# A change to a kernel

A Trainium2 kernel in raw Bass. Each change is traced through the code before it is run; then its result is given, and at the end why.

## The inputs

From the reference program:

~~~python
D_MODEL = 1024
BATCH = 1
SEQ = 512
DEPTH = 2
RMS_EPS = 1e-6
SSD_D_INNER = D_MODEL
SSD_HEAD_DIM = 64
SSD_HEADS = SSD_D_INNER // SSD_HEAD_DIM
SSD_GROUPS = 2
SSD_HEADS_PER_GROUP = SSD_HEADS // SSD_GROUPS
SSD_STATE = 128
SSD_CONV = 4
SSD_CONV_DIM = SSD_D_INNER + 2 * SSD_GROUPS * SSD_STATE
SSD_CHUNK = 128
SSD_NORM_EPS = 1e-5
RET_HEADS = 4
RET_QK_DIM = D_MODEL // 2
RET_V_DIM = D_MODEL
RET_QK_HEAD = RET_QK_DIM // RET_HEADS
RET_V_HEAD = RET_V_DIM // RET_HEADS
RET_CHUNK = 128
ROPE_BASE = 10000.0
IN_WIDTHS = (SSD_D_INNER, SSD_CONV_DIM, SSD_HEADS, RET_QK_DIM, RET_QK_DIM, RET_V_DIM, RET_V_DIM)
IN_PROJ_DIM = SSD_D_INNER + SSD_CONV_DIM + SSD_HEADS + 2 * RET_QK_DIM + 2 * RET_V_DIM
MIX_WIDTH = SSD_D_INNER + RET_V_DIM
RWKV_HEAD = 64
RWKV_HEADS = D_MODEL // RWKV_HEAD
RWKV_DECAY_LORA = 64
RWKV_A_LORA = 64
RWKV_GATE_LORA = 160
RWKV_LN_EPS = 64e-5
MOE_GROUPS = 4
MOE_EXPERTS_PER_GROUP = 4
MOE_EXPERTS = MOE_GROUPS * MOE_EXPERTS_PER_GROUP
~~~

The reference program's inputs, by name, type and shape:

~~~text
x: float32 [1, 512, 1024]
norm_mix_w: float32 [2, 1024]
norm_ffn_w: float32 [2, 1024]
norm_final_w: float32 [1024]
w_in_e: float32 [1, 1024, 5648]
ssd_conv_w: float32 [1, 4, 1536]
ssd_conv_b: float32 [1, 1536]
ssd_dt_bias: float32 [1, 16]
ssd_a_log: float32 [1, 16]
ssd_d: float32 [1, 16]
ssd_norm_w: float32 [1, 1024]
w_out_e: float32 [1, 2048, 1024]
rw_mu: float32 [1, 6, 1024]
rw_wr: float32 [1, 1024, 1024]
rw_wk: float32 [1, 1024, 1024]
rw_wv: float32 [1, 1024, 1024]
rw_wo: float32 [1, 1024, 1024]
rw_w0: float32 [1, 1024]
rw_w1: float32 [1, 1024, 64]
rw_w2: float32 [1, 64, 1024]
rw_a0: float32 [1, 1024]
rw_a1: float32 [1, 1024, 64]
rw_a2: float32 [1, 64, 1024]
rw_g1: float32 [1, 1024, 160]
rw_g2: float32 [1, 160, 1024]
rw_kk: float32 [1, 1024]
rw_ka: float32 [1, 1024]
rw_rk: float32 [1, 16, 64]
rw_lnx_w: float32 [1, 1024]
rw_lnx_b: float32 [1, 1024]
moe_wg: float32 [2, 1024, 4]
moe_bg: float32 [2, 4]
moe_we: float32 [2, 1024, 16]
moe_be: float32 [2, 16]
moe_w1: float32 [2, 16, 1024, 512]
moe_w3: float32 [2, 16, 1024, 512]
moe_w2: float32 [2, 16, 512, 1024]
~~~

## The kernel

This version passes the check below. Parts that the changes do not touch are left out, as marked.

~~~python
# ... lines 1 to 4 stand in the diff
ALU = mybir.AluOpType
ACT = mybir.ActivationFunctionType
F32 = mybir.dt.float32
I32 = mybir.dt.int32
U32 = mybir.dt.uint32
AX = mybir.AxisListType
P = 128
SEQ, D = 512, 1024
NT = SEQ // P
KD = D // P
HALF = 512
DEPTH = 2
RMS_EPS = 1e-6
S_HEADS, S_HD, S_GROUPS, S_N, S_CONV = 16, 64, 2, 128, 4
S_HPG = S_HEADS // S_GROUPS
XBC_BLOCKS = (D + 2 * S_GROUPS * S_N) // P
XPAD = SEQ + S_CONV - 1
R_HEADS, R_QK, R_V = 4, 128, 256
MOV = 4
# ... lines 24 to 26 left out
GROUPS, EPG = 4, 4
# ... lines 28 to 31 left out
UNIT_LISTS = 2 * EXPERTS + 1
# ... lines 33 to 41 left out
ROUTED = GROUPS + EXPERTS
PADDED = 3 * EPG - 2
# ... lines 44 to 53 left out
PAIRS = ((("x", 0), ("x", HALF)), (("q", 0), ("k", 0)), (("v", 0), ("v", HALF)), (("z", 0), ("z", HALF)), (("g", 0), ("g", HALF)))
# ... lines 55 to 66 left out
def shape_constants():
# ... lines 68 to 70 left out
    upto = (i[:, None] <= i[None, :])
    before = (i[:, None] < i[None, :])
    after = (i[:, None] > i[None, :])
# ... lines 74 to 84 left out
    common = np.concatenate([ident, upto, before, after, same_half, half_sel, visit, np.ones((P, P)), fold, slot_of, row_of, iota16, np.tile(head, (P, 1)), more, expert_step, row_half, -2 * visit - 1], 1).astype(f)
# ... lines 86 to 96 left out
C_IDENT, C_UPTO, C_BEFORE, C_AFTER, C_SAME = (P * n for n in range(5))
# ... lines 98 to 110 left out
L0_RET = 0
L0_QDEC = R_HEADS * P
# ... lines 113 to 118 left out
        self.engine, self.sem, self.n = engine, sem, 0
# ... lines 120 to 136 left out
    def semaphore(self, name):
        self.phase_semaphores.append(self.nc.alloc_semaphore(name))
        return self.phase_semaphores[-1]
# ... lines 140 to 143 left out
def wide(ap, *shape):
    return ap.to_broadcast(list(shape))
# ... lines 146 to 157 left out
class Norm:
    def __init__(self, t, tag, w_col, xn, ut, ms, banks, used=(None,) * NT, ffn=False):
        self.t, self.w_col, self.xn, self.ut, self.ms, self.banks, self.used = t, w_col, xn, ut, ms, banks, used
        self.s_ms, self.s_root, self.s_inv = (t.semaphore(f"{tag}_{n}") for n in ("ms", "root", "inverse"))
# ... lines 162 to 167 left out
    def root(self, act, m):
        act.wait_ge(self.s_ms, m + 1)
        self.t.nc.scalar.activation(self.ms[:, m:m + 1], self.ms[:, m:m + 1], ACT.Sqrt, bias=self.t.eps[:, 0:1]).then_inc(self.s_root, 1)
    def squares(self, act, m, ready, count):
        act.wait_ge(ready, count)
        self.t.nc.scalar.activation(self.xn[:, m, :], self.t.h[:, m, :], ACT.Square, accum_out=self.ms[:, m:m + 1]).then_inc(self.s_ms, 1)
# ... lines 174 to 176 left out
    def inverse(self, dve, m):
        dve.wait_ge(self.s_root, m + 1)
        self.t.nc.vector.reciprocal(self.ms[:, m:m + 1], self.ms[:, m:m + 1]).then_inc(self.s_inv, 1)
    def scale(self, act, m):
        act.wait_ge(self.s_inv, m + 1)
        self.t.nc.scalar.activation(self.xn[:, m, :], self.t.h[:, m, :], ACT.Copy, scale=self.ms[:, m:m + 1]).then_inc(self.s_xn, 1)
# ... lines 183 to 230 left out
class Combine:
    PAIRS = ((0, 1), (3, 4), (5, 6), (7, 2))
    def __init__(self, t, layer, rows):
        self.t, self.rows = t, rows
        sem = lambda n: t.semaphore(f"combine{layer}_{n}")
        self.s_row = [sem(f"row{i}") for i in range(2 * NT)]
        self.s_mask, self.s_masked, self.s_spread, self.s_turned, self.s_kept, self.s_part, self.s_add = (
            sem(n) for n in ("mask", "masked", "spread", "turned", "kept", "last_part", "added"))
# ... lines 239 to 273 left out
        ch.add(nc.vector.scalar_tensor_tensor(out=self.rel[0], in0=self.gone, scalar=float(FAR), in1=self.pos[:, :, :], op0=ALU.mult, op1=ALU.add))
# ... lines 275 to 326 left out
    def done(self, m):
        return 2 * NT + 2 * m + 2
class CombinedNorm:
    def __init__(self, t, c, tag, w_col, xn, ut, layer, rows, w_next):
        self.t, self.w_next = t, w_next.rearrange("(k p) n -> p k n", p=P)
        ms = c.enter_context(t.nc.sbuf_tensor(f"{tag}_ms", [P, NT], F32))
        self.norm = Norm(t, tag, w_col, xn, ut, ms, Combine.PAIRS)
# ... lines 334 to 339 left out
    def vector(self, dve):
        for m in range(NT):
            self.rows.add(dve, m)
            if m:
                self.norm.inverse(dve, m - 1)
        self.norm.inverse(dve, NT - 1)
        for m in range(NT):
            self.norm.evacuate(dve, m)
    def scalar(self, act):
        for m in range(NT):
            self.norm.squares(act, m, self.rows.s_add, self.rows.done(m))
            self.norm.root_of_sum(act, m)
            if m:
                self.norm.scale(act, m - 1)
        self.norm.scale(act, NT - 1)
    def tensor(self, pe):
        for m in range(NT):
            self.norm.transposes(pe, m)
class FirstNorm:
    LOADS = ("w0", "narrow", "w1", "rows", "w2", "layer0", "w3")
    HELD = {"w0": 1, "narrow": NT - 1}
    def __init__(self, t, c, a, xn, ut):
        self.t, self.a = t, a
        ms = c.enter_context(t.nc.sbuf_tensor("mix0_ms", [P, NT], F32))
        self.norm = Norm(t, "mix0", t.col("mix0"), xn, ut, ms, [(2 * m, 2 * m + 1) for m in range(NT)])
        self.root_table = c.enter_context(t.nc.sbuf_tensor("mix0_root_table", [P, 1], F32))
        self.s_eps = t.semaphore("eps_set")
    def sync(self, sp):
# ... lines 368 to 371 left out
        for what in self.LOADS:
# ... lines 373 to 380 left out
            else:
                slot = int(what[1])
                kh, c0 = ((0, 2 * HALF), (1, 2 * HALF), (0, 0), (0, HALF))[slot]
                sp.dma_start(t.ring[slot // 2][:, slot % 2 * HK:(slot % 2 + 1) * HK, :], win[:, kh * HK:(kh + 1) * HK, X0 + c0:X0 + c0 + HALF]
                             ).then_inc(t.s_win[slot], 16)
    def scalar(self, act):
        t, a, norm = self.t, self.a, self.norm
        act.dma_start(t.common[:, :], a["common"]).then_inc(t.s_const, 16)
        act.dma_start(t.cols[:, :], a["cols"]).then_inc(t.s_const, 16)
        act.wait_ge(self.s_eps, 3)
        t.nc.scalar.activation(self.root_table[:, :], t.eps[:, 0:1], ACT.Sqrt)
        for m in range(NT):
            norm.root(act, m)
            norm.scale(act, m)
    def vector(self, dve):
        t, norm = self.t, self.norm
        for i, eps in enumerate((RMS_EPS, 1e-5, LN_EPS)):
            t.nc.vector.memset(t.eps[:, i:i + 1], eps).then_inc(self.s_eps, 1)
        for m in range(NT):
            dve.wait_ge(t.s_x[m], 16)
            norm.mean_square(dve, m)
            norm.inverse(dve, m)
            if m == 2:
                dve.wait_ge(t.s_const, 2 * 16)
                norm.evacuate(dve, 0)
        for m in range(1, NT):
            norm.evacuate(dve, m)
        dve.wait_ge(norm.s_ev, 2 * NT)
    def tensor(self, pe):
        pe.wait_ge(self.t.s_const, 2 * 16)
        for m in range(NT):
            self.norm.transposes(pe, m)
        pe.wait_ge(self.norm.s_ev, 2 * NT)
def in_proj_phase(t, a, xn, xs, ut, s2, s3, s4, parts, xbc, xc, z, g, v, q, k, dt, bt, qr, kr, qt, kt, kd, tmp, a_dt, cum, ecum, ea):
# ... lines 415 to 453 left out
    def result(p, c, half):
        i, j = int(c[0]) - 1, int(c[1]) - 1
        kind, c0 = PAIRS[p][j]
# ... lines 457 to 465 left out
    with ExitStack() as c:
# ... lines 467 to 482 left out
        begin = FirstNorm(t, c, a, xn, ut)
        block = c.enter_context(nc.Block())
        @block.sync
        def _(sp):
            begin.sync(sp)
            def load(p, part):
                i, j = int(part[0]) - 1, int(part[1]) - 1
                kind, c0 = PAIRS[p][j]
# ... lines 491 to 686 left out
        def _(pool):
            for p in range(len(PAIRS)):
                part = {n: slots[slot] for n, slot in place[p].items()}
                def landed(n):
                    pool.wait_ge(t.s_win[place[p][n]], loaded[(p, n)])
                landed("11")
                landed("12")
                nc.gpsimd.tensor_tensor(part["12"], part["12"], part["11"], ALU.subtract).then_inc(s_t, 1)
                landed("22")
                pool.wait_ge(s_t, 4 * p + 1)
                pool.wait_ge(s_pe, made[("prod", p, "P3", 1)])
                nc.gpsimd.tensor_tensor(part["22"], part["22"], part["12"], ALU.subtract).then_inc(s_t, 1)
                pool.wait_ge(s_t, 4 * p + 2)
                pool.wait_ge(s_pe, made[("prod", p, "P1", 1)])
                nc.gpsimd.tensor_tensor(part["11"], part["22"], part["11"], ALU.subtract).then_inc(s_t, 1)
                landed("21")
                pool.wait_ge(s_pe, made[("prod", p, "P2", 1)])
                nc.gpsimd.tensor_tensor(part["21"], part["21"], part["22"], ALU.subtract).then_inc(s_t, 1)
            nc.gpsimd.memset(t.zero[:, :], 0.0)
        @block.vector
        def _(dve):
# ... lines 708 to 720 left out
            def conv(b):
                ch.link(nc.vector.tensor_scalar(xc[:, b, :], xbc[:, b, 0:SEQ], cw[:, b:b + 1], cb[:, b:b + 1],
                                                ALU.mult, ALU.add))
                for j in range(1, S_CONV):
                    w = cw[:, j * XBC_BLOCKS + b:j * XBC_BLOCKS + b + 1]
                    ins = nc.vector.scalar_tensor_tensor(out=xc[:, b, :], in0=xbc[:, b, j:j + SEQ], scalar=w,
# ... lines 727 to 729 left out
                    else:
                        ins.then_inc(s_conv, 1)
# ... lines 732 to 777 left out
            for h in range(R_HEADS):
                hs = slice(h * R_QK, (h + 1) * R_QK)
# ... lines 780 to 783 left out
def rope(nc, chain, t, dst, src, tmp, s_done):
# ... lines 785 to 789 left out
    for m in range(NT):
        c = wide(cos[:, m, :].unsqueeze(1), P, R_HEADS, h)
        s = wide(sin[:, m, :].unsqueeze(1), P, R_HEADS, h)
        x1, x2, y1, y2 = s4[:, m, :, 0:h], s4[:, m, :, h:], d4[:, m, :, 0:h], d4[:, m, :, h:]
        chain.add(nc.vector.tensor_tensor(y1, x1, c, ALU.mult))
        chain.add(nc.vector.tensor_tensor(tmp[:, 0, m], x2, s, ALU.mult))
        chain.add(nc.vector.tensor_tensor(y2, x1, s, ALU.mult))
        chain.add(nc.vector.tensor_tensor(tmp[:, 1, m], x2, c, ALU.mult))
    chain.wait()
    for m in range(NT):
# ... lines 800 to 930 stand in the diff
    LAST = [(prod, half) for prod in ("P1", "P5", "P3", "P2", "P6") for half in range(2)] + [("P7", 0), ("P4", 0), ("P7", 1), ("P4", 1)]
    SOURCES = 2
    TURNED = (6, 7)
    GOES_TO = {"P1": "11", "P5": "22", "P3": "12", "P2": "11", "P6": "12", "P7": "22", "P4": "21"}
    def __init__(self, t, c, a, y, yr, mt, early_sums, late_sums, first):
        self.t, self.y, self.yr, self.mt, self.first = t, y, yr, mt, first
        self.w = a["w_out_e"][0].rearrange("(j k p) n -> j p k n", p=P, k=KD)
        sem = lambda n: t.semaphore(f"wout_{n}")
        self.s_yr, self.s_yr_ev, self.s_scaled, self.s_tr, self.s_ev = sem("yr_turned"), sem("yr_kept"), sem("ssd_scaled"), sem("turned"), sem("kept")
        self.s_pe, self.s_add, self.s_t, self.s_left = sem("product"), sem("added"), sem("weight_sums"), sem("token_sums")
        self.norm = ffn_norm(t, c, 0, [(2 * (m % 2), 2 * (m % 2) + 1) for m in range(NT)], (None, None, 0, 1))
# ... lines 942 to 990 left out
    def product(self, pe, p, prod, half, waits):
        t, nc = self.t, self.t.nc
        a_bank, c_bank, b_bank = self.banks(p, half)
        bank = {"P5": c_bank, "P3": c_bank, "P2": b_bank}.get(prod, a_bank)
# ... lines 995 to 998 left out
        if (p, prod) == (0, "P5"):
            waits["scores"](pe)
# ... lines 1001 to 1018 left out
        t, norm = self.t, self.norm
# ... lines 1020 to 1047 left out
    def scalar(self, act):
        t, norm = self.t, self.norm
        for n in range(KD):
            act.wait_ge(self.s_tr, n + 1)
            t.nc.scalar.activation(self.mt[:, n, :], t.bank[self.TURNED[n % 2]][:, :], ACT.Copy, scale=t.col("ssdn")[:, n:n + 1]).then_inc(self.s_ev, 1)
        for m in range(NT - 1):
            norm.root(act, m)
            norm.scale(act, m)
        norm.squares(act, NT - 1, self.s_add, len(self.added))
        norm.root_of_sum(act, NT - 1)
        norm.copy_parts(act, 0, NT - 1)
        norm.copy_parts(act, NT - 1, NT)
    def token_sums(self, engine, p):
# ... lines 1061 to 1064 left out
        engine.wait_ge(self.s_left, 4 * p + 1)
        owner.tensor_tensor(late_low, late_low, late_high, ALU.add).then_inc(self.s_left, 1)
        engine.wait_ge(self.s_left, 4 * p + 2)
        owner.tensor_tensor(left["P6"], late_low, early_low, ALU.subtract).then_inc(self.s_left, 1)
        engine.wait_ge(self.s_left, 4 * p + 3)
# ... lines 1070 to 1093 left out
        bank = {"P5": c_bank, "P3": c_bank, "P2": b_bank}.get(prod, a_bank)
        i, j = (int(n) - 1 for n in self.GOES_TO[prod])
        dve.wait_ge(self.s_pe, self.made[(p, prod, half)])
        before = {"P2": (p, "P1", half), "P6": (p, "P3", half), "P7": (p, "P5", half)}.get(prod)
# ... lines 1098 to 1107 left out
    def vector(self, dve):
        t, norm = self.t, self.norm
        def squares(m, last):
            dve.wait_ge(self.s_add, self.added[last])
            norm.mean_square(dve, m)
# ... lines 1113 to 1117 left out
        for prod, half in self.LAST:
            self.add(dve, 1, prod, half)
            if prod == "P6":
                squares(half, (1, "P6", half))
                norm.inverse(dve, half)
            if (prod, half) == ("P4", 0):
                squares(2, (1, "P4", 0))
                norm.inverse(dve, 2)
                norm.evacuate(dve, 0)
        for m in range(1, NT):
# ... lines 1128 to 1134 stand in the diff
    nh = NT * S_HEADS
    with ExitStack() as c:
        s_seg = t.semaphore("ssd_segments")
        s_e = t.semaphore("ssd_decays")
        s_cb = t.semaphore("ssd_scores")
        s_cbm = t.semaphore("ssd_scores_masked")
        s_mov = t.semaphore("ssd_steps_spread")
# ... lines 1142 to 1145 left out
        s_y = t.semaphore("ssd_y")
        s_h = t.semaphore("ssd_state")
        s_t = t.semaphore("ssd_y_read")
        s_dve = t.semaphore("ssd_dve")
        s_pool = t.semaphore("ssd_pool")
        s_skip = t.semaphore("ssd_skip")
# ... lines 1152 to 1161 stand in the diff
            def front(u):
                m, gr = steps[u]
                if u >= MOV:
                    pe.wait_ge(s_mov, S_HPG * (u - MOV + 1))
                for i in range(2):
                    if u:
                        pe.wait_ge(s_e, 2 * (u - 1) + i + 1)
                    nc.tensor.matmul(t.bank[i][:, :], t.common[:, C_AFTER:C_AFTER + P], mov[:, u % MOV, i * HALF:(i + 1) * HALF],
                                     start=True, stop=True).then_inc(s_seg, 1)
                if u:
                    pe.wait_ge(s_cbm, u)
# ... lines 1173 to 1179 stand in the diff
                    front(u + 1)
                out.turn_retention(pe, u)
                pe.wait_ge(s_m, u + 1)
# ... lines 1183 to 1185 left out
                for h in range(S_HPG):
                    mm = nc.tensor.matmul(t.bank[5 + u % 2][:, h * S_HD:(h + 1) * S_HD], e[:, u % 2, h, :],
                                          xdt[:, u % 2, h * S_HD:(h + 1) * S_HD], start=True, stop=True)
                if m + 1 < NT:
                    if u:
                        pe.wait_ge(s_h, u)
                    mm = nc.tensor.matmul(t.bank[7][:, :], bt[:, m, gr * P:(gr + 1) * P], xde[:, u % 2, :], start=True, stop=True)
                if m:
                    pe.wait_ge(s_h, u - 1)
                    pe.wait_ge(s_t, u)
                    mm = nc.tensor.matmul(t.bank[3][:, :], xc[:, KD + S_GROUPS + gr, ms], state[:, gr, :], start=True, stop=True)
                mm.then_inc(s_y, 1)
            out.tensor(pe, {"y": lambda pe: pe.wait_ge(s_t, len(steps) - 1), "scores": lambda pe: pe.wait_ge(s_t, len(steps)),
# ... lines 1199 to 1204 stand in the diff
                nc.scalar.activation(y1[:, u % 2, :], y[:, m, gr * w:(gr + 1) * w], ACT.Square, accum_out=ss[:, u:u + 1]).then_inc(s_ms, 1)
            for u, (m, gr) in enumerate(steps):
                if u >= 2:
                    act.wait_ge(s_y, u - 1)
# ... lines 1209 to 1211 left out
                if u + MOV < len(steps):
                    for h in range(S_HPG):
                        col = (u + MOV) * S_HPG + h
                        nc.scalar.activation(mov[:, u % MOV, h * P:(h + 1) * P], t.common[:, C_UPTO:C_UPTO + P], ACT.Copy,
                                             scale=a_dt[:, col:col + 1]).then_inc(s_mov, 1)
# ... lines 1217 to 1219 left out
            for u in range(len(steps) - 2, len(steps)):
                squares(act, u)
            act.wait_ge(s_ms, len(steps))
            nc.scalar.activation(ss[:, :], ss[:, :], ACT.Sqrt, bias=t.eps[:, 1:2], scale=1.0 / w).then_inc(s_rs, 1)
            act.wait_ge(s_rs, 2)
            for u, (m, gr) in enumerate(steps):
                if u % 2:
                    gs = slice(gr * w, (gr + 1) * w)
                    nc.scalar.activation(y[:, m, gs], y[:, m, gs], ACT.Copy, scale=ss[:, u:u + 1]).then_inc(out.s_scaled, 1)
# ... lines 1229 to 1234 stand in the diff
                x = xs[:, m, gr * w:(gr + 1) * w].rearrange("p (h d) -> p h d", h=S_HPG)
                xd = xdt[:, u % 2, :].rearrange("p (h d) -> p h d", h=S_HPG)
                xe = xde[:, u % 2, :].rearrange("p (h d) -> p h d", h=S_HPG)
                if u >= 2:
                    pool.wait_ge(s_y, u - 1)
                dts = dt[:, m, gr * S_HPG:(gr + 1) * S_HPG]
                ch.link(nc.gpsimd.tensor_tensor(xd, x, wide(dts.unsqueeze(2), P, S_HPG, S_HD), ALU.mult))
                nc.gpsimd.tensor_tensor(xe, xd, wide(ecum[:, 2 * nh + c0:2 * nh + c0 + S_HPG].unsqueeze(2), P, S_HPG, S_HD),
                                        ALU.mult).then_inc(s_x, 1)
                if 0 < m < NT - 1:
                    pool.wait_ge(s_h, u - 1)
                    nc.gpsimd.tensor_tensor(decayed[:, gr, :].rearrange("p (h d) -> p h d", h=S_HPG),
                                            state[:, gr, :].rearrange("p (h d) -> p h d", h=S_HPG),
                                            wide(ecum[:, nh + c0:nh + c0 + S_HPG].unsqueeze(2), P, S_HPG, S_HD), ALU.mult).then_inc(s_dec, 1)
                nc.gpsimd.tensor_tensor(x, x, wide(t.row("dskip")[:, gr * S_HPG:(gr + 1) * S_HPG].unsqueeze(2), P, S_HPG, S_HD),
                                        ALU.mult).then_inc(s_skip, 1)
# ... lines 1251 to 1256 stand in the diff
                c0 = m * S_HEADS + gr * S_HPG
                gs = slice(gr * w, (gr + 1) * w)
                yy = y1[:, u % 2, :]
                dve.wait_ge(s_skip, u + 1)
                dve.wait_ge(s_y, u + 1)
                if u >= 2:
                    dve.wait_ge(s_ms, u - 1)
                if m + 1 < NT:
                    if m:
                        dve.wait_ge(s_dec, u - 1)
                        nc.vector.tensor_tensor(state[:, gr, :], decayed[:, gr, :], t.bank[7][:, :], ALU.add).then_inc(s_h, 1)
                    else:
                        nc.vector.tensor_copy(state[:, gr, :], t.bank[7][:, :]).then_inc(s_h, 1)
# ... lines 1270 to 1275 left out
                else:
                    nc.vector.tensor_tensor(yy, xs[:, m, gs], t.bank[5 + u % 2][:, :], ALU.add).then_inc(s_t, 1)
                dve.wait_ge(s_t, u + 1)
                nc.vector.tensor_tensor(y[:, m, gs], yy, z[:, m, gs], ALU.mult).then_inc(s_gate, 1)
            for u in range(len(steps)):
# ... lines 1281 to 1283 left out
                nc.vector.tensor_tensor(cbm[:, u % 2, :], t.bank[2][:, 0:P], t.common[:, C_UPTO:C_UPTO + P], ALU.mult).then_inc(s_cbm, 1)
                dve.wait_ge(s_cbm, u + 1)
                dve.wait_ge(s_e, 2 * (u + 1))
                nc.vector.tensor_tensor(e[:, u % 2], e[:, u % 2], wide(cbm[:, u % 2, :].unsqueeze(1), P, S_HPG, P), ALU.mult).then_inc(s_m, 1)
# ... lines 1288 to 1292 left out
            dve.wait_ge(s_rs, 1)
            nc.vector.reciprocal(ss[:, :], ss[:, :]).then_inc(s_rs, 1)
            dve.wait_ge(s_rs, 2)
            for u, (m, gr) in enumerate(steps):
                if u % 2 == 0:
                    gs = slice(gr * w, (gr + 1) * w)
                    nc.vector.tensor_scalar(y[:, m, gs], y[:, m, gs], ss[:, u:u + 1], None, ALU.mult).then_inc(out.s_scaled, 1)
# ... lines 1300 to 1308 left out
def ffn_norm(t, c, layer, banks, used):
    A = views(t, AT_FFN, [("ut", (KD, SEQ)), ("xn", (NT, D)), ("padded", (NT * ROUTED // EPG * PADDED,)), ("parts", (SEQ,))])
# ... lines 1311 to 1313 left out
def moe(t, a, layer, first, ending):
# ... lines 1315 to 1321 left out
    A = views(t, AT_FFN, [("ut", (KD, SEQ)), ("xn", (NT, D))])
# ... lines 1323 to 1327 left out
    ut, bank = A["ut"], t.bank
# ... lines 1329 to 1331 left out
    with ExitStack() as c:
        sem = lambda n: t.semaphore(f"moe{layer}_{n}")
        s_exp, s_route, s_pick, s_prefix, s_rank = (sem(n) for n in ("exp", "route", "picked", "prefixes", "ranked"))
        s_meta, s_inv, s_free, s_gates = sem("meta"), sem("inverse"), sem("x_free"), sem("gates_done")
# ... lines 1336 to 1344 left out
        s_half, s_y, s_ye, s_st = sem("w2_used"), sem("y"), sem("y_evacuated"), sem("y_stored")
# ... lines 1346 to 1362 left out
        begin, incl = (sb(n, [P, UNIT_LISTS]) for n in ("begin", "incl"))
# ... lines 1364 to 1383 left out
        after = ending(t, c)
        ending_rows = after.rows
        ending_rows.bind(A["ut"], pos, n_all, views(t, AT_ROWS, [("turned", (4, SEQ))])["turned"], b["y"], b["y2"])
        block = c.enter_context(nc.Block())
        halves = t.xrows.rearrange("r (h n) -> (r h) n", h=2)
        large_rows, small_rows = t.xg[0:REGION, :], t.xg[REGION:REGION + MAX_VISITS * SMALL, :]
        before, ones = t.common[:, C_BEFORE:C_BEFORE + P], t.common[:, C_ONES:C_ONES + P]
# ... lines 1391 to 1594 left out
        def _(dve):
# ... lines 1596 to 1608 left out
            bias = t.row(f"mb{layer}").rearrange("p (g e) -> p g e", e=EPG)
# ... lines 1610 to 1847 left out
def rwkv_proj_phase(t, a, ut, xj, sg, lora, weights, sigma, ag, r, k, v, g, kkn, sq, root, tmp, keep, u):
    nc = t.nc
    R, DOWN, UP, G1, K0_, V0_, G2 = (0, 1, 2, 3, 4, 6, 7, 8), 5, 9, 25, 27, 35, 43
# ... lines 1851 to 1859 left out
    up = weights[:, KD * P:KD * P + D]
    gate_down = weights[:, KD * P + D:].rearrange("p (k n) -> p k n", k=KD)
    gate_up = t.ring[0].rearrange("p k n -> p (k n)")[:, 0:2 * D]
    with ExitStack() as c:
        sem = lambda n: t.semaphore(f"rw_{n}")
# ... lines 1865 to 1872 left out
        block = c.enter_context(nc.Block())
# ... lines 1874 to 1876 left out
        def _(sp):
            def half_of(name, half, slot):
                sp.dma_start(t.ring[slot][:, :, :], a[name][0].rearrange("(k p) n -> p k n", p=P)[:, :, half * HALF:(half + 1) * HALF]
                             ).then_inc(s_w[slot], 16)
            sp.dma_start(weights[:, 0:2 * D], a["rw_lora"][0]).then_inc(s_lora, 16)
            sp.dma_start(weights[:, 2 * D:4 * D], a["rw_lora"][1]).then_inc(s_gate, 16)
            for name, half, slot, done in (("rw_wk", 0, 0, R[3] + 1), ("rw_wk", 1, 1, R[7] + 1), ("rw_wv", 0, 0, K0_ + 4), ("rw_wv", 1, 1, K0_ + 8)):
                sp.wait_ge(s_pe, done)
                half_of(name, half, slot)
            sp.wait_ge(s_pe, V0_ + 4)
            sp.dma_start(gate_up, a["rw_g2"]).then_inc(s_w[0], 16)
# ... lines 1888 to 2073 left out
                nc.vector.tensor_scalar(keep["up"], flat(keep["mid"]), LOG_DECAY, None, ALU.mult).then_inc(s_d, 1)
# ... lines 2075 to 2121 left out
        def _(pool):
            ch = Chain(pool, s_pool)
            for b in range(KD):
                pt, pinv = tmp["pt"][:, b % 2, :, 1:], tmp["pinv"][:, b % 2].rearrange("p m n -> p (m n)")
                by_chunk = r[:, b, :].rearrange("p (m n) -> p m n", m=NT)
                pool.wait_ge(s_p, EXPS * (b + 1))
                pool.wait_ge(s_rk, b + 1)
                nc.gpsimd.tensor_tensor(by_chunk, by_chunk, pt, ALU.mult).then_inc(s_out, 1)
                ch.link(nc.gpsimd.tensor_tensor(ag[:, b, :], ag[:, b, :], kkn[:, b, :], ALU.mult))
                nc.gpsimd.tensor_tensor(ag[:, b, :], ag[:, b, :], pinv, ALU.mult).then_inc(s_out, 1)
# ... lines 2132 to 2176 left out
        self.s_step, self.s_c, self.s_sq, self.s_var, self.s_rt, self.s_bv, self.s_y = (
            t.semaphore(f"{tag}_{n}") for n in ("norm", "centred", "squares", "var", "root", "bonus_v", "y_done"))
# ... lines 2179 to 2200 left out
    def scale(self, m):
        nc = self.t.nc
        self.dve.wait_ge(self.s_rt, self.begun(m) + 1)
        self.ch.link(nc.vector.reciprocal(self.var[:, m, :], self.var[:, m, :]))
        self.ch.link(nc.vector.tensor_tensor(self.heads(self.y[:, m, :]), self.heads(self.y[:, m, :]), self.per_head(self.var[:, m, :]), ALU.mult))
# ... lines 2206 to 2214 left out
    def squares(self, pool, m):
        nc, n = self.t.nc, self.begun(m)
        pool.wait_ge(self.s_c, n + 1)
        if n:
            pool.wait_ge(self.s_var, n)
        nc.gpsimd.tensor_tensor(self.sq, self.y[:, m, :], self.y[:, m, :], ALU.mult).then_inc(self.s_sq, 1)
        bonus = self.keep["bonus"][:, m * W_HEADS:(m + 1) * W_HEADS]
        nc.gpsimd.tensor_tensor(self.heads(self.v[:, m, :]), self.heads(self.v[:, m, :]), self.per_head(bonus), ALU.mult).then_inc(self.s_bv, 1)
def rwkv_scan_phase(t, a, sigma, ag, r, k, v, g, btok, ktok, u, state, keep, wo_ring, s_w):
# ... lines 2224 to 2239 left out
    with ExitStack() as c:
        sem = lambda n: t.semaphore(f"scan_{n}")
# ... lines 2242 to 2247 left out
        s_sc, s_sc_e, s_rhs, s_rhs_e, s_sa, s_sa_e = (sem(n) for n in ("scores", "scores_masked", "rhs", "rhs_evacuated", "sa", "sa_evacuated"))
        s_up, s_up_e, s_y, s_y_e, s_st = (sem(n) for n in ("update", "update_added", "y", "y_evacuated", "state"))
        block = c.enter_context(nc.Block())
# ... lines 2251 to 2263 left out
        def _(sp):
            wo = a["rw_wo"][0].rearrange("(k p) n -> p k n", p=P)
            sp.wait_ge(s_x6, 4)
            sp.wait_ge(s_set, 24)
            for i, name in enumerate(("lnw", "lnb")):
                sp.dma_start(u[name], wide(a["lnx"][i:i + 1, :], P, D)).then_inc(s_ln, 16)
            sp.wait_ge(s_up, 2 * (NT - 1))
            sp.dma_start(wo_ring[0], wo[:, :, 0:HALF]).then_inc(s_w[0], 16)
            sp.wait_ge(s_sc, 3 * len(steps) - 1)
            sp.dma_start(wo_ring[1], wo[:, :, HALF:D]).then_inc(s_w[1], 16)
        @block.tensor
        def _(pe):
# ... lines 2276 to 2283 left out
            def scores(it, kind):
                m, p = steps[it]
                ms = slice(m * P, (m + 1) * P)
                _, left, right, _ = KINDS[kind]
                f = 6 * it + 2 * kind
                if f >= 2:
                    pe.wait_ge(s_sc_e, f - 1)
                for j in range(4):
                    for rr in range(2):
                        mm = nc.tensor.matmul(t.bank[5 + (f + rr) % 3][:, j * P:(j + 1) * P], left[half(rr), 4 * p + j, ms],
                                              right[half(rr), 4 * p + j, ms], start=True, stop=True)
                mm.then_inc(s_sc, 1)
# ... lines 2296 to 2569 left out
def rwkv_out_phase(t, a, y, v, g, lnw, lnb, sq, mt, ring, s_w, keep, first):
    nc = t.nc
    LAST = NT - 1
    with ExitStack() as c:
        sem = lambda n: t.semaphore(f"out_{n}")
        s_tr, s_ev, s_pe, s_add = sem("transposed"), sem("evacuated"), sem("product"), sem("added")
        normed = HeadNorm(t, c, "out", y, v, g, lnw, lnb, sq, keep)
        norm = ffn_norm(t, c, 1, [(2 * (m % 2), 1 + 2 * (m % 2)) for m in range(NT)], (None, None, 0, 1))
        block = c.enter_context(nc.Block())
        @block.sync
        def _(sp):
            sp.wait_ge(normed.s_y, 1)
            first.load(sp)
            norm.store(sp, 1)
        @block.gpsimd
        def _(pool):
            normed.squares(pool, LAST)
# ... lines 2587 to 2648 left out
        def _(dve):
            def residual(m):
                for half in range(2):
                    dve.wait_ge(s_pe, 2 * m + half + 1)
                    hs = t.h[:, m, half * HALF:(half + 1) * HALF]
# ... lines 2654 to 2669 left out
def rwkv(t, a):
# ... lines 2671 to 2681 left out
    T = views(t, RING, [("pinv", (2, NT, P)), ("pt", (2, NT, P + 1)), ("x", (3, SEQ))])
# ... lines 2683 to 2694 left out
    state = t.zero.rearrange("p (b n) -> p b n", b=KD)
# ... lines 2696 to 2702 left out
class CombinedFinal:
    def __init__(self, t, c, a, out, w, rows, y):
        sem = lambda n: t.semaphore(f"final_{n}")
        self.t, self.out, self.w, self.y, self.final_w = t, out, w, y, a["final_w"]
        self.s_w, self.s_ms, self.s_root, self.s_inv, self.s_y, self.s_out = (sem(n) for n in ("weight", "ms", "root", "inverse", "y", "out"))
        self.ms = c.enter_context(t.nc.sbuf_tensor("final_ms", [P, NT], F32))
        self.rows = Combine(t, DEPTH - 1, rows)
    def tensor(self, pe):
        pass
# ... lines 2712 to 2717 left out
    def scalar(self, act):
        nc, ms = self.t.nc, self.ms
        for m in range(NT):
            act.wait_ge(self.rows.s_add, self.rows.done(m))
            nc.scalar.activation(self.y[:, m, :], self.t.h[:, m, :], ACT.Square, accum_out=ms[:, m:m + 1]).then_inc(self.s_ms, 1)
            act.wait_ge(self.s_ms, m + 1)
            nc.scalar.activation(ms[:, m:m + 1], ms[:, m:m + 1], ACT.Sqrt, bias=self.t.eps[:, 0:1], scale=1.0 / D).then_inc(self.s_root, 1)
    def vector(self, dve):
        nc, ms = self.t.nc, self.ms
        def finish(m):
            dve.wait_ge(self.s_root, m + 1)
            nc.vector.reciprocal(ms[:, m:m + 1], ms[:, m:m + 1]).then_inc(self.s_inv, 1)
            dve.wait_ge(self.s_inv, m + 1)
            nc.vector.scalar_tensor_tensor(out=self.y[:, m, :], in0=self.t.h[:, m, :], scalar=ms[:, m:m + 1], in1=self.w[:, :], op0=ALU.mult,
                                           op1=ALU.mult).then_inc(self.s_y, 1)
        for m in range(NT):
            self.rows.add(dve, m)
            if m == 0:
                dve.wait_ge(self.s_w, 16)
            else:
                finish(m - 1)
        finish(NT - 1)
# ... lines 2740 to 2757 left out
AT_FFN = 32832
RING = 2 * KD * HALF
def trunk(nc, a, out):
    with ExitStack() as c:
        t = Trunk(nc)
        sb = lambda name, shape, dt=F32: c.enter_context(nc.sbuf_tensor(name, shape, dt))
        t.h = sb("h", [P, NT, D])
        t.cols, t.rows = sb("cols", [P, N_COLS]), sb("rows", [P, N_ROWS])
        t.common, t.l0c = sb("common", [P, C_ALL]), sb("layer0", [P, L0_ALL])
# ... lines 2767 to 2770 left out
        t.eps = sb("eps", [P, 3])
# ... lines 2772 to 2775 left out
        t.bank = [c.enter_context(nc.psum_tensor(f"bank{i}", [P, HALF], F32)) for i in range(8)]
# ... lines 2777 to 2779 left out
        t.s_win = [c.enter_context(nc.semaphore(f"w_in_loaded{i}")) for i in range(4)]
        t.s_wout = [c.enter_context(nc.semaphore(f"w_out_loaded{i}")) for i in range(4)]
        t.s_rows = [c.enter_context(nc.semaphore(f"rows_stored{i}")) for i in range(DEPTH)]
        t.s_x = [c.enter_context(nc.semaphore(f"x_loaded{m}")) for m in range(NT)]
        t.s_const, t.s_more = c.enter_context(nc.semaphore("constants_loaded")), c.enter_context(nc.semaphore("more_constants_loaded"))
        t.s_layer0 = c.enter_context(nc.semaphore("layer0_loaded"))
        t.s_wr = [c.enter_context(nc.semaphore(f"w_r_loaded{i}")) for i in range(2)]
        t.s_clear = c.enter_context(nc.semaphore("slots_cleared"))
# ... lines 2788 to 2791 left out
        A = views(t, at, [("ut", (KD, SEQ)), ("xbc", (XBC_BLOCKS, XPAD)), ("xc", (XBC_BLOCKS, SEQ)), ("z", (NT, D)), ("g", (NT, D)),
# ... lines 2793 to 2802 left out
        R = views(t, at_xbc, [("qr", (NT, HALF)), ("kr", (NT, HALF)), ("kd", (NT, HALF))])
        qt, kt = (A[n].rearrange("p m n -> p (m n)").rearrange("p (h n) -> p h n", h=R_HEADS) for n in "qk")
        xs = views(t, at_xbc, [("xs", (NT, D))])["xs"]
# ... lines 2806 to 2809 left out
        in_proj_phase(t, a, xn, xs, A["ut"], low["s2"], low["s3"], s4, parts, A["xbc"], A["xc"], A["z"], A["g"], A["v"], A["q"], A["k"], A["dt"], A["bt"],
                      R["qr"], R["kr"], qt, kt, R["kd"], tmp, A["a_dt"], A["cum"], A["ecum"], A["ea"])
        T = views(t, at_tmp, [("s", (2, R_HEADS, P))])
        T2 = views(t, RING - 2 * R_HEADS * R_V, [("state", (2, R_HEADS, R_V))])
# ... lines 2814 to 2820 stand in the diff
        mt = views(t, at_z, [("mt", (2 * KD, SEQ))])["mt"]
        token = (HK, SEQ // 2)
        O1 = views(t, at_ut, [("s2", token), ("s3", token), ("s4", token)])
        O2 = views(t, AT_FFN + 2 * KD * SEQ + NT * ROUTED // EPG * PADDED + SEQ, [("s2", token), ("s3", token)])
        O3 = views(t, AT_W2_FREE, [("s4", token)])
# ... lines 2826 to 2832 stand in the diff
        rows0 = views(t, RING, [("rows", (2 * NT, D))])["rows"]
        moe(t, a, 0, first, lambda t, c: CombinedNorm(t, c, "mix1", t.col("mix1"), xn1, ut1, 0, rows0, a["rw_wr"][0]))
        first = rwkv(t, a)
        F = views(t, 0, [("y", (NT, D)), ("free", (NT, D)), ("rows", (2 * NT, D))])
        moe(t, a, 1, first, lambda t, c: CombinedFinal(t, c, a, out, t.zero, F["rows"], F["y"]))
def kernel(**inputs):
    import concourse.bacc as bacc
    from concourse.bass_utils import run_bass_kernel_spmd
# ... lines 2841 to 2846 left out
    common, layer0 = shape_constants()
# ... lines 2848 to 2878 left out
~~~

## The check

Each version is built for the chip and then run in the instruction-level simulator with its race detector on. The run must end, and the outputs must be finite and agree with the reference within bounds. A version can fail by a data race, a semaphore race, a deadlock, NaN or inf, wrong values, a read of memory that it has not written, or a refusal by the build. The simulator fills memory that was never written with NaN and refuses most reads of bytes that still belong to an earlier tile. The race detector takes semaphore waits and drains, with what follows from them, as order. Queue order serves between TensorE's matmuls and transposes, except in the row-tile case below; on another engine it does not order a compute instruction's write after an earlier compute instruction's read, whatever the distance. It also counts as data races, when nothing orders them, two engines on one PSUM bank and 32-partition quadrant, reads included; two matmuls from different row tiles of one tiling mode into one bank and quadrant; and two Pool instructions in which different Q7 cores both read or both write the same 16 partitions, the cores being counted from each operand's start partition. A wait on an engine's compute instruction covers its earlier compute instructions. Most reads of SBUF or PSUM bytes last written under another tensor's name are refused, padding included.

## Change 1, to the kernel above

~~~diff
--- before.py
+++ after.py
@@ -1,4 +1,5 @@
 from contextlib import ExitStack
+from dataclasses import dataclass
 import concourse.bass as bass
 import numpy as np
 from concourse import mybir
@@ -800,131 +801,148 @@
         y1, y2 = d4[:, m, :, 0:h], d4[:, m, :, h:]
         nc.vector.tensor_tensor(y1, y1, tmp[:, 0, m], ALU.subtract).then_inc(s_done, 1)
         nc.vector.tensor_tensor(y2, y2, tmp[:, 1, m], ALU.add).then_inc(s_done, 1)
-def retention_phase(t, qt, kt, kd, v, g, s, state, yraw, y, a_dt, mov):
+@dataclass
+class SimpleEngines:
+    tensor: object
+    scalar: object
+    vector: object
+    gpsimd: object
+    after_products: object
+    banks_read: object
+    steps_spread: object
+    done: object
+def retention(t, c, qt, kt, kd, v, g, s, state, yraw, y, a_dt, mov):
     nc = t.nc
     gamma = [1.0 - 2.0 ** (-5.0 - h) for h in range(R_HEADS)]
-    with ExitStack() as c:
-        s_qk = t.semaphore("ret_scores")
-        s_msk = t.semaphore("ret_masked")
-        s_y = t.semaphore("ret_y")
-        s_up = t.semaphore("ret_update")
-        s_st = t.semaphore("ret_state")
-        s_raw = t.semaphore("ret_raw")
-        s_ms = t.semaphore("ret_ms")
-        s_rt = t.semaphore("ret_root")
-        s_rs = t.semaphore("ret_rs")
-        s_g = t.semaphore("ret_gated")
-        ss = c.enter_context(nc.sbuf_tensor("ret_ss", [P, NT, R_HEADS], F32))
-        block = c.enter_context(nc.Block())
-        @block.tensor
-        def _(pe):
-            def scores(m):
-                ms = slice(m * P, (m + 1) * P)
-                if m >= 2:
-                    pe.wait_ge(s_msk, m - 1)
-                for h in range(R_HEADS):
-                    mm = nc.tensor.matmul(t.bank[m % 2][:, h * P:(h + 1) * P], kt[:, h, ms], qt[:, h, ms], start=True, stop=True)
-                mm.then_inc(s_qk, 1)
-            scores(0)
-            for m in range(NT):
-                if m + 1 < NT:
-                    scores(m + 1)
-                    if m:
-                        pe.wait_ge(s_st, R_HEADS * m)
-                    for h in range(R_HEADS):
-                        mm = nc.tensor.matmul(t.bank[6 + h // 2][:, (h % 2) * R_V:(h % 2 + 1) * R_V], kd[:, m, h * P:(h + 1) * P],
-                                              v[:, m, h * R_V:(h + 1) * R_V], start=True, stop=True)
-                    mm.then_inc(s_up, 1)
-                pe.wait_ge(s_msk, m + 1)
-                if m >= 2:
-                    pe.wait_ge(s_raw, R_HEADS * (m - 1))
+    s_qk = t.semaphore("ret_scores")
+    s_msk = t.semaphore("ret_masked")
+    s_y = t.semaphore("ret_y")
+    s_up = t.semaphore("ret_update")
+    s_st = t.semaphore("ret_state")
+    s_raw = t.semaphore("ret_raw")
+    s_ms = t.semaphore("ret_ms")
+    s_rt = t.semaphore("ret_root")
+    s_rs = t.semaphore("ret_rs")
+    s_g = t.semaphore("ret_gated")
+    s_done = t.semaphore("ret_done")
+    s_spread = t.semaphore("ret_steps_spread")
+    ss = c.enter_context(nc.sbuf_tensor("ret_ss", [P, NT, R_HEADS], F32))
+    def tensor(pe):
+        def scores(m):
+            ms = slice(m * P, (m + 1) * P)
+            if m >= 2:
+                pe.wait_ge(s_msk, m - 1)
+            for h in range(R_HEADS):
+                mm = nc.tensor.matmul(t.bank[m % 2][:, h * P:(h + 1) * P], kt[:, h, ms], qt[:, h, ms], start=True, stop=True)
+            mm.then_inc(s_qk, 1)
+        scores(0)
+        for m in range(NT):
+            if m + 1 < NT:
+                scores(m + 1)
                 if m:
                     pe.wait_ge(s_st, R_HEADS * m)
                 for h in range(R_HEADS):
-                    o = t.bank[2 + 2 * (m % 2) + h // 2][:, (h % 2) * R_V:(h % 2 + 1) * R_V]
-                    mm = nc.tensor.matmul(o, s[:, m % 2, h, :], v[:, m, h * R_V:(h + 1) * R_V], start=True, stop=m == 0)
+                    mm = nc.tensor.matmul(t.bank[6 + h // 2][:, (h % 2) * R_V:(h % 2 + 1) * R_V], kd[:, m, h * P:(h + 1) * P],
+                                          v[:, m, h * R_V:(h + 1) * R_V], start=True, stop=True)
+                mm.then_inc(s_up, 1)
+            pe.wait_ge(s_msk, m + 1)
+            if m >= 2:
+                pe.wait_ge(s_raw, R_HEADS * (m - 1))
+            if m:
+                pe.wait_ge(s_st, R_HEADS * m)
+            for h in range(R_HEADS):
+                o = t.bank[2 + 2 * (m % 2) + h // 2][:, (h % 2) * R_V:(h % 2 + 1) * R_V]
+                mm = nc.tensor.matmul(o, s[:, m % 2, h, :], v[:, m, h * R_V:(h + 1) * R_V], start=True, stop=m == 0)
+                if m:
+                    mm = nc.tensor.matmul(o, qt[:, h, m * P:(m + 1) * P], state[:, (m - 1) % 2, h, :], start=False, stop=True)
+            mm.then_inc(s_y, 1)
+    def scalar(act):
+        def root(act, m):
+            act.wait_ge(s_ms, R_HEADS * (m + 1))
+            nc.scalar.activation(ss[:, m, :], ss[:, m, :], ACT.Sqrt, bias=t.eps[:, 0:1]).then_inc(s_rt, 1)
+        def scale(act, m):
+            act.wait_ge(s_rs, m + 1)
+            act.wait_ge(s_g, m + 1)
+            for h in range(R_HEADS):
+                hs = slice(h * R_V, (h + 1) * R_V)
+                nc.scalar.activation(y[:, m, hs], y[:, m, hs], ACT.Copy, scale=ss[:, m, h:h + 1])
+        for m in range(NT):
+            act.wait_ge(s_y, m + 1)
+            for h in range(R_HEADS):
+                o = t.bank[2 + 2 * (m % 2) + h // 2][:, (h % 2) * R_V:(h % 2 + 1) * R_V]
+                nc.scalar.activation(yraw[:, m, h * R_V:(h + 1) * R_V], o, ACT.Copy,
+                                     scale=t.l0c[:, L0_QDEC + h:L0_QDEC + h + 1]).then_inc(s_raw, 1)
+            if m:
+                root(act, m - 1)
+            if m >= 2:
+                scale(act, m - 2)
+        root(act, NT - 1)
+        scale(act, NT - 2)
+    def gpsimd(pool):
+        upto = wide(t.common[:, C_UPTO:C_UPTO + P].unsqueeze(1), P, S_HPG, P)
+        for u in range(MOV):
+            c0 = u * S_HPG
+            nc.gpsimd.tensor_tensor(mov[:, u, :].rearrange("p (h n) -> p h n", h=S_HPG), upto,
+                                    wide(a_dt[:, c0:c0 + S_HPG].unsqueeze(2), P, S_HPG, P), ALU.mult).then_inc(s_spread, 1)
+        for m in range(NT - 1):
+            pool.wait_ge(s_ms, R_HEADS * (m + 1))
+            nc.gpsimd.tensor_tensor(y[:, m, :], yraw[:, m, :], g[:, m, :], ALU.mult).then_inc(s_g, 1)
+    def vector(dve):
+        table = t.l0c[:, L0_RET:L0_RET + R_HEADS * P].rearrange("p (h n) -> p h n", h=R_HEADS)
+        def squares(m):
+            dve.wait_ge(s_raw, R_HEADS * (m + 1))
+            for h in range(R_HEADS):
+                hs = slice(h * R_V, (h + 1) * R_V)
+                nc.vector.tensor_tensor_reduce(y[:, m, hs], yraw[:, m, hs], yraw[:, m, hs], 1.0 / R_V, 0.0, ALU.mult, ALU.add,
+                                               ss[:, m, h:h + 1]).then_inc(s_ms, 1)
+        def inverse(m):
+            dve.wait_ge(s_rt, m + 1)
+            nc.vector.reciprocal(ss[:, m, :], ss[:, m, :]).then_inc(s_rs, 1)
+        def norm(m):
+            dve.wait_ge(s_rs, m + 1)
+            for h in range(R_HEADS):
+                hs = slice(h * R_V, (h + 1) * R_V)
+                nc.vector.scalar_tensor_tensor(out=y[:, m, hs], in0=yraw[:, m, hs], scalar=ss[:, m, h:h + 1],
+                                               in1=g[:, m, hs], op0=ALU.mult, op1=ALU.mult).then_inc(s_done, 1)
+        for m in range(NT):
+            dve.wait_ge(s_qk, m + 1)
+            if m >= 2:
+                dve.wait_ge(s_y, m - 1)
+            nc.vector.tensor_tensor(s[:, m % 2], t.bank[m % 2][:, :].rearrange("p (h n) -> p h n", h=R_HEADS), table,
+                                    ALU.mult).then_inc(s_msk, 1)
+            if m + 1 < NT:
+                dve.wait_ge(s_up, m + 1)
+                if m:
+                    dve.wait_ge(s_st, R_HEADS * m)
+                if m >= 2:
+                    dve.wait_ge(s_y, m)
+                for h in range(R_HEADS):
+                    up = t.bank[6 + h // 2][:, (h % 2) * R_V:(h % 2 + 1) * R_V]
                     if m:
-                        mm = nc.tensor.matmul(o, qt[:, h, m * P:(m + 1) * P], state[:, (m - 1) % 2, h, :], start=False, stop=True)
-                mm.then_inc(s_y, 1)
-        @block.scalar
-        def _(act):
-            def root(act, m):
-                act.wait_ge(s_ms, R_HEADS * (m + 1))
-                nc.scalar.activation(ss[:, m, :], ss[:, m, :], ACT.Sqrt, bias=t.eps[:, 0:1]).then_inc(s_rt, 1)
-            def scale(act, m):
-                act.wait_ge(s_rs, m + 1)
-                act.wait_ge(s_g, m + 1)
-                for h in range(R_HEADS):
-                    hs = slice(h * R_V, (h + 1) * R_V)
-                    nc.scalar.activation(y[:, m, hs], y[:, m, hs], ACT.Copy, scale=ss[:, m, h:h + 1])
-            for m in range(NT):
-                act.wait_ge(s_y, m + 1)
-                for h in range(R_HEADS):
-                    o = t.bank[2 + 2 * (m % 2) + h // 2][:, (h % 2) * R_V:(h % 2 + 1) * R_V]
-                    nc.scalar.activation(yraw[:, m, h * R_V:(h + 1) * R_V], o, ACT.Copy,
-                                         scale=t.l0c[:, L0_QDEC + h:L0_QDEC + h + 1]).then_inc(s_raw, 1)
-                if m:
-                    root(act, m - 1)
-                if m >= 2:
-                    scale(act, m - 2)
-            root(act, NT - 1)
-            scale(act, NT - 2)
-        @block.gpsimd
-        def _(pool):
-            upto = wide(t.common[:, C_UPTO:C_UPTO + P].unsqueeze(1), P, S_HPG, P)
-            for u in range(MOV):
-                c0 = u * S_HPG
-                nc.gpsimd.tensor_tensor(mov[:, u, :].rearrange("p (h n) -> p h n", h=S_HPG), upto,
-                                        wide(a_dt[:, c0:c0 + S_HPG].unsqueeze(2), P, S_HPG, P), ALU.mult)
-            for m in range(NT - 1):
-                pool.wait_ge(s_ms, R_HEADS * (m + 1))
-                nc.gpsimd.tensor_tensor(y[:, m, :], yraw[:, m, :], g[:, m, :], ALU.mult).then_inc(s_g, 1)
-        @block.vector
-        def _(dve):
-            table = t.l0c[:, L0_RET:L0_RET + R_HEADS * P].rearrange("p (h n) -> p h n", h=R_HEADS)
-            def squares(m):
-                dve.wait_ge(s_raw, R_HEADS * (m + 1))
-                for h in range(R_HEADS):
-                    hs = slice(h * R_V, (h + 1) * R_V)
-                    nc.vector.tensor_tensor_reduce(y[:, m, hs], yraw[:, m, hs], yraw[:, m, hs], 1.0 / R_V, 0.0, ALU.mult, ALU.add,
-                                                   ss[:, m, h:h + 1]).then_inc(s_ms, 1)
-            def inverse(m):
-                dve.wait_ge(s_rt, m + 1)
-                nc.vector.reciprocal(ss[:, m, :], ss[:, m, :]).then_inc(s_rs, 1)
-            def norm(m):
-                dve.wait_ge(s_rs, m + 1)
-                for h in range(R_HEADS):
-                    hs = slice(h * R_V, (h + 1) * R_V)
-                    nc.vector.scalar_tensor_tensor(out=y[:, m, hs], in0=yraw[:, m, hs], scalar=ss[:, m, h:h + 1],
-                                                   in1=g[:, m, hs], op0=ALU.mult, op1=ALU.mult)
-            for m in range(NT):
-                dve.wait_ge(s_qk, m + 1)
-                if m >= 2:
-                    dve.wait_ge(s_y, m - 1)
-                nc.vector.tensor_tensor(s[:, m % 2], t.bank[m % 2][:, :].rearrange("p (h n) -> p h n", h=R_HEADS), table,
-                                        ALU.mult).then_inc(s_msk, 1)
-                if m + 1 < NT:
-                    dve.wait_ge(s_up, m + 1)
-                    if m:
-                        dve.wait_ge(s_st, R_HEADS * m)
-                    if m >= 2:
-                        dve.wait_ge(s_y, m)
-                    for h in range(R_HEADS):
-                        up = t.bank[6 + h // 2][:, (h % 2) * R_V:(h % 2 + 1) * R_V]
-                        if m:
-                            ins = nc.vector.scalar_tensor_tensor(out=state[:, m % 2, h, :], in0=state[:, (m - 1) % 2, h, :],
-                                                                 scalar=gamma[h] ** P, in1=up, op0=ALU.mult, op1=ALU.add)
-                        else:
-                            ins = nc.vector.tensor_copy(state[:, m % 2, h, :], up)
-                        ins.then_inc(s_st, 1)
-                if m:
-                    squares(m - 1)
-                if m >= 2:
-                    inverse(m - 2)
-            inverse(NT - 2)
-            squares(NT - 1)
-            inverse(NT - 1)
-            norm(NT - 1)
+                        ins = nc.vector.scalar_tensor_tensor(out=state[:, m % 2, h, :], in0=state[:, (m - 1) % 2, h, :],
+                                                             scalar=gamma[h] ** P, in1=up, op0=ALU.mult, op1=ALU.add)
+                    else:
+                        ins = nc.vector.tensor_copy(state[:, m % 2, h, :], up)
+                    ins.then_inc(s_st, 1)
+            if m:
+                squares(m - 1)
+            if m >= 2:
+                inverse(m - 2)
+        inverse(NT - 2)
+        squares(NT - 1)
+        inverse(NT - 1)
+        norm(NT - 1)
+    def after_products(engine):
+        engine.wait_ge(s_y, NT)
+    def banks_read(engine):
+        engine.wait_ge(s_msk, NT)
+        engine.wait_ge(s_raw, R_HEADS * NT)
+        engine.wait_ge(s_st, R_HEADS * (NT - 1))
+    def steps_spread(engine):
+        engine.wait_ge(s_spread, MOV)
+    def done(engine):
+        engine.wait_ge(s_done, R_HEADS * NT)
+    return SimpleEngines(tensor, scalar, vector, gpsimd, after_products, banks_read, steps_spread, done)
 class OutProjection:
     ORDER = [("P1", 0), ("P1", 1), ("P2", 0)] + [(prod, half) for prod in ("P5", "P3") for half in range(2)] + [("P2", 1)] + [
         (prod, half) for prod in ("P6", "P7", "P4") for half in range(2)]
@@ -1128,7 +1146,7 @@
             norm.evacuate(dve, m)
         norm.inverse(dve, NT - 1)
         norm.scale_on_vector(dve, NT - 1)
-def ssd_phase(t, xc, xs, bt, z, dt, a_dt, mov, ecum, e, xdt, xde, state, decayed, y1, cbm, y, ending):
+def ssd_phase(t, beginning, xc, xs, bt, z, dt, a_dt, mov, ecum, e, xdt, xde, state, decayed, y1, cbm, y, ending):
     nc = t.nc
     steps = [(m, gr) for m in range(NT) for gr in range(S_GROUPS)]
     w = S_HPG * S_HD
@@ -1152,10 +1170,12 @@
         s_ms = t.semaphore("ssd_ms")
         s_rs = t.semaphore("ssd_rs")
         ss = c.enter_context(nc.sbuf_tensor("ssd_ss", [P, len(steps)], F32))
+        begin = beginning(t, c)
         out = ending(t, c)
         block = c.enter_context(nc.Block())
         @block.sync
         def _(sp):
+            begin.done(sp)
             out.sync(sp)
         @block.tensor
         def _(pe):
@@ -1173,7 +1193,11 @@
                 ms = slice(m * P, (m + 1) * P)
                 nc.tensor.matmul(t.bank[2][:, 0:P], xc[:, KD + gr, ms], xc[:, KD + S_GROUPS + gr, ms],
                                  start=True, stop=True).then_inc(s_cb, 1)
+            begin.tensor(pe)
+            begin.banks_read(pe)
+            begin.steps_spread(pe)
             front(0)
+            begin.done(pe)
             for u, (m, gr) in enumerate(steps):
                 ms = slice(m * P, (m + 1) * P)
                 if u + 1 < len(steps):
@@ -1199,6 +1223,7 @@
                             "state": lambda pe: pe.wait_ge(s_h, len(steps) - S_GROUPS)})
         @block.scalar
         def _(act):
+            begin.scalar(act)
             def squares(act, u):
                 m, gr = steps[u]
                 act.wait_ge(s_gate, u + 1)
@@ -1229,6 +1254,8 @@
             out.scalar(act)
         @block.gpsimd
         def _(pool):
+            begin.gpsimd(pool)
+            begin.after_products(pool)
             ch = Chain(pool, s_pool)
             for u, (m, gr) in enumerate(steps):
                 c0 = m * S_HEADS + gr * S_HPG
@@ -1251,6 +1278,7 @@
             out.gpsimd(pool, lambda pool: pool.wait_ge(s_gate, len(steps)))
         @block.vector
         def _(dve):
+            begin.vector(dve)
             ch = Chain(dve, s_dve)
             def tail(u):
                 m, gr = steps[u]
@@ -2814,7 +2842,7 @@
         yr = views(t, at_xc, [("yr", (NT, D))])["yr"]
         yraw = views(t, 0, [("yraw", (NT, D))])["yraw"]
         S3 = {**views(t, at_ut, [("mov", (MOV, S_HPG * P))]), **views(t, at_xbc + NT * D, [("y1", (2, HALF)), ("cbm", (2, P))])}
-        retention_phase(t, qt, kt, R["kd"], A["v"], A["g"], T["s"], T2["state"], yraw, yr, A["a_dt"], S3["mov"])
+        beginning = lambda t, c: retention(t, c, qt, kt, R["kd"], A["v"], A["g"], T["s"], T2["state"], yraw, yr, A["a_dt"], S3["mov"])
         S1 = views(t, at_q, [("e", (2, S_HPG, P)), ("xdt", (2, HALF)), ("xde", (2, HALF))])
         S2 = views(t, at_tmp, [("state", (S_GROUPS, HALF)), ("decayed", (S_GROUPS, HALF))])
         ys = A["v"]
@@ -2826,7 +2854,7 @@
         t.recycle_semaphores()
         first = FirstExpert(t, a, 0)
         out_projection = lambda t, c: OutProjection(t, c, a, ys, yr, mt, (O1["s2"], O1["s3"], O1["s4"]), (O2["s2"], O2["s3"], O3["s4"]), first)
-        ssd_phase(t, A["xc"], xs, A["bt"], A["z"], A["dt"], A["a_dt"], S3["mov"], A["ecum"], S1["e"], S1["xdt"], S1["xde"],
+        ssd_phase(t, beginning, A["xc"], xs, A["bt"], A["z"], A["dt"], A["a_dt"], S3["mov"], A["ecum"], S1["e"], S1["xdt"], S1["xde"],
                   S2["state"], S2["decayed"], S3["y1"], S3["cbm"], ys, out_projection)
         xn1 = views(t, RING + 7 * KD * SEQ, [("xn", (NT, D))])["xn"]
         ut1 = views(t, RING, [("ut", (KD, SEQ))])["ut"]
~~~

### Trace

1. The hunks in order.
 - Import: `dataclass` is added; no buffer is touched.
 - `retention_phase` becomes `retention(t, c, ...)`. It makes the same ten semaphores plus `s_done` and `s_spread`, and allocates `ret_ss` [P, 4, 4] F32. The four engine bodies become closures, with helpers `after_products`, `banks_read`, `steps_spread` and `done`. Its own `Block` goes.
 - `ssd_phase` takes `beginning`. It calls it before `ending`. SP runs `begin.done`. PE runs `begin.tensor`, `banks_read`, `steps_spread`, `front(0)`, then `begin.done`. ACT and DVE run their closures first. Pool runs its closure and then `after_products`.
 - `trunk`: the call becomes a lambda over the same views, passed to `ssd_phase`.

2. What went with the old `Block`: the boundary between retention and the scan. Everything that crosses it must now rest on the four helpers or on the semaphores of the scan. The crossings include `mov` (Pool to PE), PSUM banks 0 to 7, the `q`/`k` area reused by `e`/`xdt`/`xde`, the `s` area reused by the scan's `state`, the `kd` area reused by `y1`/`cbm`, `v` reused as `ys`, and `yr`, which `out.turn_retention` is to read.

3. PE, retention part, with NT = 4. `scores(0)` and `scores(1)` fill banks 0 and 1; updates for m = 0 to 2 write banks 6 and 7; the outputs go to banks 2/3 for even m and 4/5 for odd m. `s_qk` ends at 4, `s_up` at 3, `s_y` at 4. The waits inside are m = 2: `s_msk` 1 for scores, then `s_msk` 3, `s_raw` 4, `s_st` 8; m = 3: `s_msk` 4, `s_raw` 8, `s_st` 12. Producers: DVE gives `s_msk` once per m (4), and `s_st` four times for m = 0, 1, 2 (12); ACT gives `s_raw` four per m (16). The retention part runs to its end.

4. Is PSUM free for `front(0)`? It writes banks 0 and 1 and 128 columns of bank 2. `banks_read` waits `s_msk` 4, `s_raw` 16 and `s_st` 12. The last reader of banks 0/1 is the mask multiply, of banks 2 to 5 the ACT copy, of 6/7 the DVE state update. All three counts are reached exactly and name the last reader, so no bank is shared with a pending read. Closed by `engine.wait_ge(s_raw, R_HEADS * NT)` and its neighbours.

5. Is `mov` written before PE reads it? Pool's loop `for u in range(MOV)` has four multiplies, each with `.then_inc(s_spread, 1)`; `steps_spread` waits 4. `front(0)` takes `mov[:, 0, ...]`, and `front(1)` to `front(3)` take slots 1 to 3, all covered. ACT's later refill of a slot comes in the loop after a PE product; the line between is left out. Closed for the printed reads by `engine.wait_ge(s_spread, MOV)`.

6. Does `e`, put over the old `q`, meet a retention matmul still reading `qt`? `e` is 2 * 8 * 128 = 2048 words, `xdt` and `xde` 1024 each. Matmuls start and complete in program order per the Trainium skill's TensorE page, so any wait on `s_seg` comes after the retention matmuls. Pool's `xdt`/`xde` writes fall after `after_products`, i.e. `s_y` at 4, whose last increment follows every read of `kt`. The ACT wait ahead of the write of `e` is left out, but its input bank is filled by PE after retention. No conflict appears here.

7. `cbm` sits at `at_xbc + NT * D + 1024`, inside `kd` (words 4096 to 6143 after `at_xbc`). Its DVE write needs the score matmul in bank 2, which PE issues after the last `kd` matmul; DVE has also waited `s_up` 3 itself. The scan's `state` over `s` is written by DVE behind `dve.wait_ge(s_y, u + 1)` of the scan, later than all retention products. These two hold.

8. Now the count of `s_done`. The helper is `engine.wait_ge(s_done, R_HEADS * NT)`, that is 4 * 4 = 16. Who increments it? The four closures are printed in full, so every increment can be listed.
 - DVE: `norm(m)` has `.then_inc(s_done, 1)` on each of four `scalar_tensor_tensor` calls. Is `norm` called for each m? The DVE loop calls `squares(m - 1)` and `inverse(m - 2)`; after it come `inverse(NT - 2)`, `squares(NT - 1)`, `inverse(NT - 1)`, `norm(NT - 1)`. One call only, m = 3: 4 increments.
 - ACT: `scale(act, m)` covers m = 0 (at loop m = 2), m = 1 (at loop m = 3) and m = 2 (the last line). Its line is `nc.scalar.activation(y[:, m, hs], y[:, m, hs], ACT.Copy, scale=ss[:, m, h:h + 1])`, with no `then_inc`.
 - Pool: its products increment `s_spread` and `s_g`. PE increments `s_qk`, `s_up`, `s_y`.
 So `s_done` ends at 4, and 16 is never reached.

9. Could something else raise it? `s_done` is a local name in `retention`, allocated as "ret_done" and handed out only through the closure `done`, which only waits. The `s_done` of `rope` is a parameter of another function. Nothing in `ssd_phase` can reach it.

10. Who blocks? PE issues `front(0)` and stops at `begin.done(pe)`, before the loop over `steps`; SP stops at its first instruction. The scan's `s_y` then stays 0. DVE stops in `tail` at `dve.wait_ge(s_y, u + 1)` at the latest; Pool does u = 0 and 1 and stops at `pool.wait_ge(s_y, u - 1)` for u = 2; ACT stops on PE's `s_seg` or `s_y`. No engine has an increment left that frees PE.

11. Does a race come before the stop? Retention's own loops keep all their waits: Pool's `y` product waits `s_ms` 4(m + 1); ACT's scale waits `s_rs` and `s_g`. Past them only step u = 0 and Pool's u = 0, 1 run. Pool's in-place multiply by `dskip` touches `xs`, the first 4096 words after `at_xbc`, below `kd`, and no retention closure reads `xs`. `yr` is not yet read by PE, because `turn_retention` stands behind the blocked wait. `ret_ss` adds 64 bytes per partition beside `ssd_ss`, so space is no concern.

12. Weighing: the bank, `mov` and overlay crossings close. The wait for 16 against 4 possible increments fails on every schedule, and the work before it shows no race. The forecast is a hang with PE and SP waiting on `ret_done`, found as a deadlock.

Verdict before the run: it deadlocks (chance of passing: 2 in 100).

### Result

The version deadlocked.

~~~text
DeadlockException: Deadlock detected!
simulate(): machine quiescent with 30 timeline(s) still parked — deadlock:
  core 0 I-1431: parked on SemWait { wait: SyncWait { sync_type: semaphore, id: 153, ant_name: Some("ret_done"), wait_mode: sem_ge_imm, wait_value: Some(16), wait_reg: None }, receive_overhead_ns: 0 }
  core 0 I-1538: parked on SemWait { wait: SyncWait { sync_type: semaphore, id: 153, ant_name: Some("ret_done"), wait_mode: sem_ge_imm, wait_value: Some(16), wait_reg: None }, receive_overhead_ns: 12 }
  core 0 I-2095: parked on SemWait { wait: SyncWait { sync_type: semaphore, id: 155, ant_name: Some("wout_yr_turned"), wait_mode: sem_ge_imm, wait_value: Some(1), wait_reg: None }, receive_overhead_ns: 8 }
  core 0 I-2249: parked on SemWait { wait: SyncWait { sync_type: semaphore, id: 135, ant_name: Some("ssd_y"), wait_mode: sem_ge_imm, wait_value: Some(1), wait_reg: None }, receive_overhead_ns: 35 }
[cut]
~~~

## Trying a fix

Step 8 found this fault: both `ret_done` waits in the message, at I-1431 and I-1538, need 16, and only the four increments in `norm(NT - 1)` exist. The 12 ACT products in `scale` must supply the rest. The `wout_yr_turned` and `ssd_y` waits for 1 follow from the blocked PE.

~~~diff
--- before.py
+++ after.py
@@ -866,5 +866,5 @@
             for h in range(R_HEADS):
                 hs = slice(h * R_V, (h + 1) * R_V)
-                nc.scalar.activation(y[:, m, hs], y[:, m, hs], ACT.Copy, scale=ss[:, m, h:h + 1])
+                nc.scalar.activation(y[:, m, hs], y[:, m, hs], ACT.Copy, scale=ss[:, m, h:h + 1]).then_inc(s_done, 1)
         for m in range(NT):
             act.wait_ge(s_y, m + 1)
~~~

ACT's three `scale` calls give 12 increments and DVE's `norm` gives 4, so `s_done` reaches 16. Since 16 is the total, the order between the two engines does not matter, and the wait covers every final write of `yr`. No new wait is added, so no cycle arises. The risk is a race in the scan or the projection that the deadlock hid, in overlays or left-out lines; the printed crossings look closed. Chance of passing: 85 in 100.

The patched version passed the check.

The pass confirms the missing increments as the only fault this check finds, and that the hidden race the forecast feared does not show in the simulator; it tells nothing of a chip, where the patched version was not run. The patch cures the fault: the 12 finishing ACT products are now counted, so the guard on `yr` is real. It adds no wait and gives up no part of the change. The printed code shows no other place to mend.

## Why change 1 failed

A wait above every possible increment never ends; that rule follows from the code and the message. Before the change the activation in `scale` lacked an increment too, but retention had its own `Block`, whose end stood between it and the scan, and nothing waited on such a semaphore. A chip would hang too: the Trainium skill's page on debugging hangs names unsatisfiable semaphore waits as a cause. Not run there.

The trace in hindsight. The verdict before the run was right, and by the real cause. Steps 8 and 9 decided it, and they hold. Step 2 leaves `yraw` and the `state` of retention out of its list of crossings. Both lie below `RING`; the lines of the projection that may reuse that space are left out, and `begin.done(sp)` is the printed wait ahead of `out.sync(sp)`. Step 3 lists only part of PE's waits: among others the `s_msk` 2 ahead of `scores(3)` is missing, and all of PE's waits are met. Steps 5 and 6 rested partly on left-out lines (the wait before ACT refills `mov`, the wait before `e` is written) and said so. Step 10 placed the ACT stop on `s_seg` or `s_y` without the left-out lines; the message shows a wait on `wout_yr_turned`, which the step does not name, but not which engine holds it. Step 11 named no second fault, and none showed. The pass of the patched version supports steps 4 to 7 for the simulator only.

To carry over. When a phase boundary is replaced by a completion semaphore, list on every engine the instructions that finish the guarded buffer. Check that the increments that exist can reach the wait value, and that they cannot reach it before the last of that work is done; an increment on an engine's last such compute instruction covers its earlier compute instructions.
